# A change to a kernel

A Trainium2 kernel in Tile for eight cores. Each change is traced through the code before it is run; then its result is given, and at the end why.

## The inputs

From the reference program:

~~~python
D_MODEL = 1024
BATCH = 1
SEQ = 256
DEPTH = 2
CHUNK = 64
Q_BLOCK = 128
EPS = 1e-6
A_HEADS = 8
A_NOPE = 64
A_ROPE = 32
A_VDIM = 64
A_QLORA = 256
A_KVLORA = 128
ROPE_THETA = 10000.0
B_HEADS = 4
B_DIM = 64
POOL_WINDOWS = (2, 4, 8, 16)
POOL_CH = 64
A_WIDTH = A_HEADS * A_VDIM
B_WIDTH = B_HEADS * B_DIM
C_WIDTH = len(POOL_WINDOWS) * POOL_CH
D_MIX = A_WIDTH + B_WIDTH + C_WIDTH
A_IN = A_QLORA + A_KVLORA + A_ROPE
B_IN = 3 * B_WIDTH
D_IN = A_IN + B_IN + C_WIDTH
N_GROUPS = 4
EXPERTS_PER_GROUP = 8
TOP_K_INNER = 2
D_EXPERT = 256
kernel_name = 'hybrid_mla_stickbreak_pool_hmoe'
_drawn_inputs = setup_float32
def setup_float32(seed: int = 0) -> dict:
    key = jax.random.key(0)
    ks = jax.random.split(key, 20)
    L, D = DEPTH, D_MODEL
    def nrm(k, shape, fan_in):
        return jax.random.normal(k, shape, jnp.float32) * (fan_in ** -0.5)
    def gain(k, shape):
        return 1.0 + 0.02 * jax.random.normal(k, shape, jnp.float32)
    return {
        'x': jax.random.normal(ks[0], (BATCH, SEQ, D), jnp.float32),
        'norm1_g': gain(ks[1], (L, D)),
        'w_in': nrm(ks[2], (L, D, D_IN), D),
        'q_norm_g': gain(ks[3], (L, A_QLORA)),
        'w_uq': nrm(ks[4], (L, A_QLORA, A_HEADS * (A_NOPE + A_ROPE)), A_QLORA),
        'kv_norm_g': gain(ks[5], (L, A_KVLORA)),
        'w_ukv': nrm(ks[6], (L, A_KVLORA, A_HEADS * (A_NOPE + A_VDIM)), A_KVLORA),
        'pool_w': nrm(ks[7], (L, len(POOL_WINDOWS), POOL_CH, POOL_CH), POOL_CH),
        'pool_scale': gain(ks[8], (L, C_WIDTH)),
        'w_out': nrm(ks[9], (L, D_MIX, D), D_MIX),
        'norm2_g': gain(ks[10], (L, D)),
        'w_group': nrm(ks[11], (L, D, N_GROUPS), D),
        'b_group': 0.01 * jax.random.normal(ks[12], (L, N_GROUPS), jnp.float32),
        'w_expert': nrm(ks[13], (L, D, N_GROUPS * EXPERTS_PER_GROUP), D),
        'b_expert': 0.01 * jax.random.normal(ks[14], (L, N_GROUPS * EXPERTS_PER_GROUP), jnp.float32),
        'w_gate': nrm(ks[15], (L, N_GROUPS, EXPERTS_PER_GROUP, D, D_EXPERT), D),
        'w_up': nrm(ks[16], (L, N_GROUPS, EXPERTS_PER_GROUP, D, D_EXPERT), D),
        'w_down': nrm(ks[17], (L, N_GROUPS, EXPERTS_PER_GROUP, D_EXPERT, D), D_EXPERT),
        'final_g': gain(ks[18], (D,)),
    }
def setup_float32(seed=0):
    import zlib
    import numpy as np
    out = dict(_drawn_inputs(seed))
    spreads = {}
    factors = {'q_norm_g': 8.0, 'kv_norm_g': 2.823, 'b_group': 3.026, 'final_g': 8.481, 'b_expert': 3.218}
    for name, (base, spread) in spreads.items():
        noise = np.random.default_rng([zlib.crc32(name.encode()), seed]).standard_normal(out[name].shape)
        drawn = base * np.exp(spread * noise) if base else spread * noise
        out[name] = __import__('jax').numpy.asarray(drawn.astype(out[name].dtype))
    for name, factor in factors.items():
        out[name] = (out[name] * factor).astype(out[name].dtype)
    return out
def setup_inputs():
    return {k: jnp.asarray(v).astype(jnp.bfloat16) for k, v in setup_float32(0).items()}
~~~

## The kernel

This version passes the check below. Parts that the changes do not touch are left out, as marked.

~~~python
import numpy as np
import concourse.bass as bass
from concourse import mybir
BF = mybir.dt.bfloat16
F16 = mybir.dt.float16
F32 = mybir.dt.float32
U16 = mybir.dt.uint16
ALU = mybir.AluOpType
ACT = mybir.ActivationFunctionType
AX = mybir.AxisListType
ALLC = ("core_a", "core_b", "hbm")
G8 = [list(range(8))]
EPS = 1e-6
BIG = 60000.0
def input_shard_spec():
    return {
        "w_uq": (None, None, ALLC),
        "w_ukv": (None, None, ALLC),
        "w_out": (None, None, ALLC),
        "pool_scale": (None, ALLC),
# ... lines 21 to 28 left out
for _n, _w in (("ident", 128), ("nident", 128), ("ident_big", 128), ("mneg", 128), ("lneg", 128), ("neg8", 128),
               ("utri", 128), ("ones", 128), ("iota1", 32)):
# ... lines 31 to 33 left out
def _consts():
    p = np.arange(128)[:, None]
    c = np.arange(128)[None, :]
    a = np.zeros((128, C16_W), np.float16)
    def put(n, v):
        a[:, C16[n][0]:C16[n][1]] = v
    put("ident", p == c)
# ... lines 41 to 46 left out
    put("ones", 1.0)
    put("iota1", np.arange(1, 33)[None, :])
    es = ((np.arange(1024)[None, :] // 32) == np.arange(32)[:, None]).astype(np.float16)
    wm = np.zeros((4, 128, 384), np.float16)
    for g, w in enumerate((2, 4, 8, 16)):
        t = np.arange(256)
        full = ((t[None, :] - t[:, None] >= 0) & (t[None, :] - t[:, None] < w)) / np.minimum(t + 1.0, w)[None, :]
        full = full - np.eye(256)
        wm[g, :, 0:256] = full[0:128]
        wm[g, :, 256:384] = full[128:256, 128:256]
    pos = np.arange(256, dtype=np.float32)
    inv = 10000.0 ** (-np.arange(0, 32, 2, dtype=np.float32) / 32)
    ang = inv[:, None] * pos[None, :]
    cos, sin = np.cos(ang), np.sin(ang)
    cs64 = np.concatenate([cos, cos, -sin, sin], 0)
    cs = np.concatenate([cs64, cs64], 0).astype(np.float32)
    slot = np.zeros((128, 4), np.float32)
    slot[:, 0] = np.arange(128) % 32 + 1
    f32c = np.concatenate([cs, slot], 1).astype(np.float32)
    mk = np.zeros((2, 2, 256), np.float32)
    t = np.arange(256)
    mk[0, 0] = -BIG * (t < 64)
    mk[1, 0] = -BIG * ((t >= 128) & (t < 192))
    mk[0, 1] = BIG * ((t >= 64) & (t < 128))
    mk[1, 1] = BIG * (t >= 192)
    return a, es, wm, f32c, mk
def kernel(tc, ins, outs):
    nc = tc.nc
    a16, es_np, wm_np, f32_np, mk_np = _consts()
    c16_d = nc.inline_tensor(a16, name="c16")
    es_d = nc.inline_tensor(es_np, name="es")
# ... lines 78 to 84 stand in the diff
    with tc.sbuf_pool(name="cst", bufs=1) as cp, tc.sbuf_pool(name="wk", bufs=1) as wk, tc.sbuf_pool(name="wp", bufs=6) as wp, \
            tc.psum_pool(name="psa", bufs=5) as ppa, tc.psum_pool(name="psb", bufs=3) as ppb:
        def ps(shape=(128, 512), dt=F32):
            return ppa.tile(list(shape), dt, tag="psa", name="psa")
        def psB(shape=(128, 512), dt=F32):
            return ppb.tile(list(shape), dt, tag="psb", name="psb")
        nc.scalar.preload_act_table_set("natural_log_exp_and_others")
# ... lines 92 to 119 stand in the diff
            pw_ = psB()
            for i in range(n):
                nc.tensor.matmul(pw_[:, 0:cols], warm[:, 0:128], warm[:, 0:cols], start=True, stop=True)
        keep_warm(7)
        pid = nc.sync.partition_id()
# ... lines 125 to 131 stand in the diff
        wrf = [cp.tile([128, 36], F32, name=f"wrf{l}") for l in range(2)]
        pw = [cp.tile([64, 32], BF, name=f"pw{l}") for l in range(2)]
        bias = cp.tile([128, 2, 36], BF, name="bias")
# ... lines 135 to 141 stand in the diff
            if len(bulk) >= 4:
                tc.add_manual_dep(d.ins, bulk[-4], SYNC, reason="bulk pacing")
            bulk.append(d.ins.name)
        def load_attn(l):
            w = ins["w_in"][l].rearrange("(k p) c -> p k c", p=128)
            q = nc.sync.dma_start if l == 0 else bdma
            q(out=wA[l][:, :, 256:416], in_=w[:, :, 256:416]) if l == 0 else q(wA[l][:, :, 256:416], w[:, :, 256:416])
            if l == 0:
                nc.sync.dma_start(out=wA[l][:, :, 0:256], in_=w[:, :, 0:256])
            else:
                bdma(wA[l][:, 0:4, 0:256], w[:, 0:4, 0:256])
                bdma(wA[l][:, 4:8, 0:256], w[:, 4:8, 0:256])
            nc.gpsimd.tensor_copy(wA[l][:, :, 416:432], wA[l][:, :, 400:416])
            nc.gpsimd.tensor_copy(wA[l][:, :, 432:448], wA[l][:, :, 384:400])
            for a, b in ((wA[l][:, :, 448:512], w[:, :, bass.ds(hb * 64 + 416, 64)]),
                         (wA[l][:, :, 512:576], w[:, :, bass.ds(hb * 64 + 672, 64)]),
                         (wA[l][:, :, 576:608], w[:, :, bass.ds(pid * 32 + 928, 32)]),
                         (wA[l][:, :, 608:672], w[:, :, bass.ds(hb * 64 + 1184, 64)])):
                if l == 0:
                    nc.sync.dma_start(out=a, in_=b)
# ... lines 162 to 169 stand in the diff
            eng.dma_start(out=wo[l][0:64], in_=o[0:512].rearrange("(r p) d -> p r d", p=64))
            eng.dma_start(out=wo[l][64:96], in_=o[512:768].rearrange("(r p) d -> p r d", p=32))
            eng.dma_start(out=wo[l][96:128], in_=o[768:1024].rearrange("(r p) d -> p r d", p=32))
            eng.dma_start(out=wr[l][:, 0:32], in_=ins["w_expert"][l])
            eng.dma_start(out=wr[l][:, 32:36], in_=ins["w_group"][l])
        def load_moe(l):
            for e in range(4):
                wgu[l][e] = wp.tile([128, 8, 512], BF, tag="wgu", name=f"wgu{l}{e}")
                for hh in range(2):
                    ks = slice(hh * 4, hh * 4 + 4)
                    bdma(wgu[l][e][:, ks, 0:256], ins["w_gate"][l, 0, e].rearrange("(k p) f -> p k f", p=128)[:, ks])
                    bdma(wgu[l][e][:, ks, 256:512], ins["w_up"][l, 0, e].rearrange("(k p) f -> p k f", p=128)[:, ks])
# ... lines 182 to 204 stand in the diff
        load_small2(1, nc.sync)
# ... lines 206 to 212 stand in the diff
        nc.vector.tensor_copy(g1c[:], gp[:, 0:16])
        def act(o, i, f, **kw):
            return nc.scalar.activation(o, i, f, **kw)
        def rsq(o, i, key, scale=1.0, n=128):
            act(o, i, ACT.Ln, bias=epst[key][0:n, :], scale=scale)
# ... lines 218 to 227 stand in the diff
                for kk in range(2):
                    k = 2 * k2 + kk
                    nc.tensor.transpose(tp[:, kk * 256 + t * 128:kk * 256 + t * 128 + 128], xt[:, t, k * 128:(k + 1) * 128], idb[:])
            for kk in range(2):
                k = 2 * k2 + kk
# ... lines 233 to 254 stand in the diff
                nc.vector.tensor_copy(gsl[:, 0:1], g1c[:, bass.ds(pid_v + 8, 1)])
                nc.vector.tensor_copy(gsl[:, 1:2], gcol[:, bass.ds(pid_v + R_G2, 1)])
# ... lines 257 to 268 stand in the diff
            with tc.collective(replica_groups=G8, shared_outs=[dst], sems=1) as cc:
                (recv,) = cc.sems
# ... lines 271 to 291 stand in the diff
                i = 0
                for xx in parts:
                    for k in range(8):
                        nc.tensor.matmul(p[:, 0:256], wA[l][:, k, c0:c0 + 128], xx[:, k, :], start=(i == 0), stop=(i == n - 1))
# ... lines 296 to 371 stand in the diff
            sT = ps()
            nc.tensor.matmul(sT[:, 0:256], kTl[:, 0:128], qTl[:, 0:256], start=True, stop=False, skip_group_check=True)
            nc.tensor.matmul(sT[:, 256:384], kTl[:, 128:256], qTl[:, 128:256], start=False, stop=False, skip_group_check=True)
            ez = wk.tile([128, 384], F32, name="ez")
            lz = wk.tile([128, 384], F32, name="lz")
            sp = wk.tile([128, 384], F16, name="sp")
            az = wk.tile([128, 384], F16, name="az")
            act(ez[:], z[:, 0:384], ACT.Exp, scale=0.125)
# ... lines 380 to 399 stand in the diff
            dT = wk.tile([64, 256], F16, name="dT")
            nc.vector.tensor_copy(dT[:], pd[0:64, 0:256])
            mixed = wk.tile([128, 256], F16, name="mixed")
# ... lines 403 to 418 stand in the diff
                tpx = ps((128, 1024), BF)
                for t in range(2):
                    nc.tensor.transpose(tpx[:, t * 128:t * 128 + 128], xsl[:, t, :], idb[:])
                nc.vector.tensor_copy(xres[0][:], tpx[:, 0:256])
                nc.scalar.copy(xr16[0][:], tpx[:, 0:256])
            prep_late(l)
            pT2 = ps()
            for r in range(8):
# ... lines 427 to 439 stand in the diff
            pK = psB()
            for t in range(2):
                for r in range(8):
                    nc.tensor.matmul(pK[:, t * 128:t * 128 + 128], every[:, r, t * 128:t * 128 + 128], wo[l][:, r, :], start=(r == 0), stop=False)
                nc.tensor.matmul(pK[:, t * 128:t * 128 + 128], xr16[l][:, t * 128:t * 128 + 128], C("ident"), start=False, stop=True)
# ... lines 445 to 452 stand in the diff
            rsq(rt[:], ls[:, :, 36], "1024")
            lg = wk.tile([128, 2, 36], F32, name="lg")
            gm = wk.tile([128, 2], F32, name="gm")
            pen = wk.tile([128, 2, 4], F32, name="pen")
            elm = wk.tile([128, 2, 32], F32, name="elm")
            top = wk.tile([128, 2, 8], F32, name="top")
            for t in range(2):
                nc.vector.scalar_tensor_tensor(lg[:, t, :], ls[:, t, 0:36], rt[:, t:t + 1], bias[:, l, :], ALU.mult, ALU.add)
            nc.vector.tensor_reduce(gm[:], lg[:, :, 32:36], AX.X, ALU.max)
            for t in range(2):
                nc.vector.tensor_scalar(pen[:, t, :], lg[:, t, 32:36], gm[:, t:t + 1], -1e30, ALU.is_lt, ALU.mult)
            nc.vector.tensor_tensor(elm[:].rearrange("p t (g e) -> p t g e", g=4), lg[:, :, 0:32].rearrange("p t (g e) -> p t g e", g=4),
                                    pen[:].unsqueeze(3).broadcast_to([128, 2, 4, 8]), ALU.add)
            for t in range(2):
                nc.vector.max(top[:, t, :], elm[:, t, :])
            sel = wk.tile([128, 2, 32], F16, name="sel")
            nc.vector.tensor_tensor(sel[:], elm[:], top[:, :, 1:2].broadcast_to([128, 2, 32]), ALU.is_ge)
            pc = ps()
            nc.tensor.matmul(pc[:, 0:32], C("utri"), sel[:, 0, :], start=True, stop=True)
            nc.tensor.matmul(pc[:, 32:64], C("utri"), sel[:, 1, :], start=True, stop=False)
            nc.tensor.matmul(pc[:, 32:64], C("ones"), sel[:, 0, :], start=False, stop=True)
            pos = wk.tile([128, 2, 32], F16, name="pos")
            nc.vector.tensor_tensor(pos[:], pc[:, 0:64].rearrange("p (t e) -> p t e", t=2), sel[:], ALU.mult)
            P = wk.tile([128, 2, 4, 32], F16, name="P")
            for t in range(2):
                nc.vector.tensor_tensor(P[:, t], pos[:, t, bass.ds(pid_v * 4, 4)].unsqueeze(2).broadcast_to([128, 4, 32]),
                                        C("iota1").unsqueeze(1).broadcast_to([128, 4, 32]), ALU.is_equal)
# ... lines 480 to 486 left out
            for t in range(2):
                act(ge[:, t, :], lg[:, t, 32:36], ACT.Exp, bias=negm[:, t, 1:2], accum_out=gs[:, t:t + 1])
                act(ee[:, t, :], elm[:, t, :], ACT.Exp, bias=negm[:, t, 0:1])
                last_exp = act(e2[:, t:t + 1], top[:, t, 1:2], ACT.Exp, bias=negm[:, t, 0:1])
            tl = nc.scalar.preload_act_table_set("silu_and_others")
            if tl is not None:
                tc.add_manual_dep(tl.ins, last_exp.ins.name, NOSYNC, reason="table after the exps")
            ts = wk.tile([128, 8, 128], F16, name="ts")
            for h in range(2):
                pg = ps()
# ... lines 497 to 502 left out
                if h == 0:
                    nc.vector.tensor_tensor(ts[:, 0:4, :], pg[:].rearrange("p (r s) -> p r s", r=4),
                                            gs4.unsqueeze(2).broadcast_to([128, 4, 128]), ALU.mult)
                else:
                    for rr in range(4):
                        act(ts[:, 4 + rr, :], pg[:, rr * 128:rr * 128 + 128], ACT.Copy, scale=gs4[:, rr:rr + 1])
            wsum = wk.tile([128, 2], F32, name="wsum")
            nc.vector.scalar_tensor_tensor(wsum[:], e2[:], 1.0, gs[:], ALU.add, ALU.mult)
            nc.vector.reciprocal(wsum[:], wsum[:])
            cmb = wk.tile([128, 2, 32], F32, name="cmb")
            for t in range(2):
                nc.vector.scalar_tensor_tensor(cmb[:, t, :], ee[:, t, :], wsum[:, t:t + 1], sel[:, t, :], ALU.mult, ALU.mult)
            slr = wk.tile([128, 2, 6], BF, name="slr")
            for t in range(2):
                nc.vector.tensor_copy(slr[:, t, 2:6], cmb[:, t, bass.ds(pid_v * 4, 4)])
            nc.vector.tensor_copy(slr[:, :, 0], rt[:])
            nc.vector.tensor_tensor(slr[:, :, 1], rt[:], slr[:, :, 0], ALU.subtract)
            psl = psB()
            for t in range(2):
                nc.tensor.matmul(psl[:, 0:6], P[:, t].rearrange("p e s -> p (e s)"), slr[:, t, :], start=(t == 0), stop=(t == 1))
# ... lines 523 to 529 stand in the diff
            nc.vector.tensor_tensor(rslot[:, 0:1], rslot[:, 1:2], psl[:, 1:2], ALU.add)
            cslot = wk.tile([128, 1], F32, name="cslot")
            for e in range(4):
# ... lines 533 to 539 stand in the diff
            si = act(sil[:], pgu[:, 0:256], ACT.Silu, scale=rslot[:, 0:1])
            tl = nc.scalar.preload_act_table_set("natural_log_exp_and_others")
            if tl is not None:
                tc.add_manual_dep(tl.ins, si.ins.name, NOSYNC, reason="table after silu")
            hid = wk.tile([128, 256], F16, name="hid")
            nc.vector.scalar_tensor_tensor(hid[:], pgu[:, 256:512], cslot[:], sil[:], ALU.mult, ALU.mult)
            def scat(r2):
                pb = psB()
                for rr in range(2):
                    r = 2 * r2 + rr
                    nc.tensor.matmul(pb[:, rr * 256:rr * 256 + 256], es[:, r * 128:r * 128 + 128], posT[:], start=True, stop=True)
                nc.vector.tensor_scalar(PT[:, 2 * r2:2 * r2 + 2, :].rearrange("p r t -> p (r t)"), pb[:], cf[:, 256:257], None, ALU.is_equal)
            scat_mm = []
            ph = ps((128, 1024), F16)
            for f in range(2):
                nc.tensor.transpose(ph[:, f * 128:f * 128 + 128], hid[:, f * 128:f * 128 + 128], C("ident"))
            hT = wk.tile([128, 2, 128], F16, name="hT")
            nc.vector.tensor_copy(hT[:].rearrange("p f s -> p (f s)"), ph[:, 0:256])
            ysl = wk.tile([128, 8, 128], F16, name="ysl")
            for hh in range(2):
                py = ps()
# ... lines 561 to 563 left out
                                         start=(f == 0), stop=(f == 1), tile_position=(0, 32 * e))
                dst = ysl[:, hh * 4:hh * 4 + 4, :].rearrange("p r d -> p (r d)")
                if hh == 0:
                    nc.vector.tensor_copy(dst, py[:])
                else:
                    nc.scalar.copy(dst, py[:])
            gather(rec[:], ysl[:], "R p S f -> S p R f", how="rearrange")
            for r2 in range(4):
                scat(r2)
            pxx = ps()
            for r in range(8):
                nc.tensor.matmul(pxx[:, 0:256], rec[:, r, :], PT[:, r, :], start=(r == 0), stop=(r == 7))
# ... lines 576 to 582 stand in the diff
            if l == 0:
                nc.vector.tensor_scalar_mul(pay[:, 0:256].bitcast(F16), xm[:], gsl[:, 0:1])
            else:
                fx = wk.tile([128, 256], F16, name="fx")
                nc.vector.tensor_scalar_mul(fx[:], xm[:], gsl[:, 3:4])
                pf = ps((128, 1024), F16)
# ... lines 589 to 595 stand in the diff
            gather(nxt[:], pay[:], "R p f -> S p R f")
            if l == 0:
                nc.scalar.copy(xr16[1][:], xm[:])
            ssq = wk.tile([128, 2], F32, name="ssq")
            nc.vector.tensor_reduce(ssq[:], nxt[:, :, 256:260].bitcast(F32).rearrange("p r t -> p t r"), AX.X, ALU.add)
            hi = nxt[:, :, 0:256].bitcast(F16)
        rf = wk.tile([128, 2], F32, name="rf")
        rsq(rf[:], ssq[:], "1", scale=1.0 / 1024)
        ob = xt
        for t in range(2):
            src = nxt[:, :, t * 128:t * 128 + 128].bitcast(F16)
# ... lines 607 to 609 left out
            else:
                act(dst, src, ACT.Copy, scale=rf[:, t:t + 1])
            (nc.sync, nc.scalar)[t].dma_start(out=out[0, t * 128:t * 128 + 128, :], in_=ob[:, t, :])
~~~

## The check

Each version is built for the chip and then run in the instruction-level simulator with its race detector on. The run must end, and the outputs must be finite and agree with the reference within bounds. A version can fail by a data race, a semaphore race, a deadlock, NaN or inf, wrong values, a read of memory that it has not written, or a refusal by the build. The simulator fills memory that was never written with NaN and refuses most reads of bytes that still belong to an earlier tile. Tile gives a tile its slot at its first write; tiles of one tag take their slots in the order in which the code first writes them, while other ready work may be reordered; a deadlock over slots is found when the kernel is built. The race detector takes semaphore waits and drains, with what follows from them, as order. Queue order serves between TensorE's matmuls and transposes, except in the row-tile case below; on another engine it does not order a compute instruction's write after an earlier compute instruction's read, whatever the distance. It also counts as data races, when nothing orders them, two engines on one PSUM bank and 32-partition quadrant, reads included; two matmuls from different row tiles of one tiling mode into one bank and quadrant; and two Pool instructions in which different Q7 cores both read or both write the same 16 partitions, the cores being counted from each operand's start partition. A wait on an engine's compute instruction covers its earlier compute instructions. Most reads of SBUF or PSUM bytes last written under another tensor's name are refused, padding included.

## Change 1, to the kernel above

~~~diff
--- before.py
+++ after.py
@@ -78,7 +78,8 @@
     wm_d = nc.inline_tensor(wm_np, name="wmt")
     f32_d = nc.inline_tensor(f32_np, name="cf32")
     mk_d = nc.inline_tensor(mk_np, name="mkrows")
-    idh_d = nc.inline_tensor(np.eye(128, dtype=np.float16), name="idh")
+    import ml_dtypes
+    idb_d = nc.inline_tensor(np.eye(128).astype(ml_dtypes.bfloat16), name="idb")
     out = outs[0]
     SYNC = mybir.DependencyInfo(mybir.DependencyClass.Sync, mybir.DependencyReason.DATA)
     NOSYNC = mybir.DependencyInfo(mybir.DependencyClass.NoSync, mybir.DependencyReason.DATA)
@@ -92,28 +93,28 @@
         x = ins["x"]
         xt = cp.tile([128, 2, 1024], BF, name="xt")
         xsl = cp.tile([128, 2, 128], BF, name="xsl")
-        idh = cp.tile([128, 128], F16, name="idh")
         idb = cp.tile([128, 128], BF, name="idb")
         c16 = cp.tile([128, C16_W], F16, name="c16")
         es = cp.tile([32, 1024], F16, name="es")
         cf = cp.tile([128, 260], F32, name="cf")
         rows1 = cp.tile([16, 128], BF, name="rows1")
         rows2 = cp.tile([32, 128], BF, name="rows2")
+        rowsq = cp.tile([8, 128], BF, name="rowsq")
         for t in range(2):
             nc.sync.dma_start(out=xt[:, t, :], in_=x[0, t * 128:(t + 1) * 128, :])
-        nc.scalar.dma_start(out=idh[:], in_=idh_d[:, :])
+        nc.scalar.dma_start(out=idb[:], in_=idb_d[:, :])
         nc.scalar.dma_start(out=rows1[:], in_=ins["norm1_g"].rearrange("l (k p) -> (l k) p", p=128))
         warm = cp.tile([128, 512], BF, name="warm")
         nc.vector.memset(warm[:], 0.0)
         onesf = cp.tile([128, 128], F32, name="onesf")
-        e128 = cp.tile([128, 128], F32, name="e128")
-        e256 = cp.tile([128, 128], F32, name="e256")
+        ec = cp.tile([128, 2, 128], BF, name="ec")
         nc.vector.memset(onesf[:], 1.0)
-        nc.vector.memset(rows2[:], 0.0)
-        nc.gpsimd.memset(e128[:], 128 * EPS / 1024)
-        nc.gpsimd.memset(e256[:], 256 * EPS / 1024)
+        nc.gpsimd.memset(ec[:, 0], EPS * 8 / 1024)
+        nc.gpsimd.memset(ec[:, 1], EPS * 16 / 1024)
+        nc.gpsimd.memset(rowsq[:], 0.0)
+        nc.gpsimd.memset(rows2[:], 0.0)
         epst = {}
-        for key, v in (("1", EPS), ("128", 128 * EPS * EPS), ("256", 256 * EPS * EPS), ("1024", 1024 * EPS)):
+        for key, v in (("1", EPS), ("k", EPS * EPS), ("q", 96 * EPS * EPS), ("1024", 1024 * EPS)):
             epst[key] = cp.tile([128, 1], F32, name=f"eps{key}")
             nc.gpsimd.memset(epst[key][:], v)
         def keep_warm(n, cols=512):
@@ -125,7 +126,7 @@
         pid_v = nc.vector.partition_id()
         hb = nc.sync.snap(pid // 2)
         wA = [cp.tile([128, 8, 672], BF, name=f"wA{l}") for l in range(2)]
-        wuq = [cp.tile([128, 2, 96], BF, name=f"wuq{l}") for l in range(2)]
+        wuq = [cp.tile([128, 2, 128], BF, name=f"wuq{l}") for l in range(2)]
         wukv = [cp.tile([128, 128], BF, name=f"wukv{l}") for l in range(2)]
         wo = [cp.tile([128, 8, 128], BF, name=f"wo{l}") for l in range(2)]
         wr = [cp.tile([128, 36], BF, name=f"wr{l}") for l in range(2)]
@@ -135,7 +136,7 @@
         wgu = [[None] * 4 for l in range(2)]
         wd = [cp.tile([128, 4, 2, 1024], BF, name=f"wd{l}") for l in range(2)]
         wmt = cp.tile([128, 384], F16, name="wmt")
-        qk = cp.tile([98, 2, 256], F32, name="qk")
+        qk = [cp.tile([98, 2, 256], (F32, F16)[l], name=f"qk{l}") for l in range(2)]
         bulk = []
         def bdma(o, i):
             d = nc.sync.dma_start(out=o, in_=i)
@@ -162,8 +163,10 @@
                 else:
                     bdma(a, b)
         def load_small(l, eng):
-            eng.dma_start(out=wuq[l][:], in_=ins["w_uq"][l].rearrange("(k p) c -> p k c", p=128))
+            eng.dma_start(out=wuq[l][:, :, 0:96], in_=ins["w_uq"][l].rearrange("(k p) c -> p k c", p=128))
             eng.dma_start(out=wukv[l][:], in_=ins["w_ukv"][l])
+            nc.gpsimd.tensor_copy(wuq[l][:, :, 96:112], wuq[l][:, :, 80:96])
+            nc.gpsimd.tensor_copy(wuq[l][:, :, 112:128], wuq[l][:, :, 64:80])
         def load_small2(l, eng):
             nc.sync.dma_start(out=pw[l][:], in_=ins["pool_w"][l, bass.ds(hb, 1), :, bass.ds((pid % 2) * 32, 32)].rearrange("a c d -> (a c) d"))
             o = ins["w_out"][l]
@@ -182,23 +185,24 @@
             for e in range(4):
                 for f in range(2):
                     bdma(wd[l][:, e, f], ins["w_down"][l, 0, e, f * 128:f * 128 + 128, :])
+        R_G2, R_GQ, R_GK, R_FIN, R_PS = 0, 16, 20, 22, 30
+        nc.scalar.dma_start(out=rowsq[0:4, :], in_=ins["q_norm_g"].rearrange("l (k p) -> (l k) p", p=128))
+        nc.scalar.dma_start(out=rowsq[4:6, :], in_=ins["kv_norm_g"].rearrange("l (k p) -> (l k) p", p=128))
         load_attn(0)
-        nc.gpsimd.dma_start(out=rows2[0:16, :], in_=ins["norm2_g"].rearrange("l (k p) -> (l k) p", p=128))
-        nc.gpsimd.dma_start(out=rows2[16:20, :], in_=ins["q_norm_g"].rearrange("l (k p) -> (l k) p", p=128))
-        nc.gpsimd.dma_start(out=rows2[20:22, :], in_=ins["kv_norm_g"].rearrange("l (k p) -> (l k) p", p=128))
-        nc.gpsimd.dma_start(out=rows2[22:30, :], in_=ins["final_g"].rearrange("(k p) -> k p", p=128))
-        nc.gpsimd.dma_start(out=rows2[30:32, 0:32], in_=ins["pool_scale"][:, :])
-        R_G2, R_GQ, R_GK, R_FIN, R_PS = 0, 16, 20, 22, 30
-        load_small(0, nc.scalar)
-        nc.scalar.dma_start(out=c16[:], in_=c16_d[:, :])
-        nc.scalar.dma_start(out=cf[:], in_=f32_d[:, :])
-        nc.scalar.dma_start(out=qk[96:98], in_=mk_d[:, :, :])
+        nc.sync.dma_start(out=cf[:], in_=f32_d[:, :])
+        load_small(0, nc.sync)
+        nc.sync.dma_start(out=c16[:], in_=c16_d[:, :])
+        nc.sync.dma_start(out=qk[0][96:98], in_=mk_d[:, :, :])
+        nc.sync.dma_start(out=wmt[:], in_=wm_d[bass.ds(hb, 1)].rearrange("a p c -> (a p) c"))
+        nc.sync.dma_start(out=rows2[0:16, :], in_=ins["norm2_g"].rearrange("l (k p) -> (l k) p", p=128))
+        nc.sync.dma_start(out=rows2[22:30, :], in_=ins["final_g"].rearrange("(k p) -> k p", p=128))
+        nc.sync.dma_start(out=rows2[30:32, 0:32], in_=ins["pool_scale"][:, :])
+        load_small2(0, nc.sync)
         nc.sync.dma_start(out=xsl[:], in_=x[0, :, bass.ds(nc.sync.snap(pid * 128), 128)].rearrange("(t p) d -> p t d", p=128))
-        nc.sync.dma_start(out=wmt[:], in_=wm_d[bass.ds(hb, 1)].rearrange("a p c -> (a p) c"))
-        load_small2(0, nc.sync)
-        nc.gpsimd.dma_start(out=bias[:, :, 0:32], in_=ins["b_expert"][:, :].unsqueeze(0).broadcast_to([128, 2, 32]))
-        nc.gpsimd.dma_start(out=bias[:, :, 32:36], in_=ins["b_group"][:, :].unsqueeze(0).broadcast_to([128, 2, 4]))
-        nc.gpsimd.dma_start(out=es[:], in_=es_d[:, :])
+        nc.sync.dma_start(out=bias[:, :, 0:32], in_=ins["b_expert"][:, :].unsqueeze(0).broadcast_to([128, 2, 32]))
+        nc.sync.dma_start(out=bias[:, :, 32:36], in_=ins["b_group"][:, :].unsqueeze(0).broadcast_to([128, 2, 4]))
+        nc.sync.dma_start(out=es[:], in_=es_d[:, :])
+        nc.gpsimd.dma_start(out=qk[1][96:98], in_=mk_d[:, :, :])
         load_moe(0)
         load_attn(1)
         load_small(1, nc.sync)
@@ -206,7 +210,6 @@
         load_moe(1)
         def C(n, rows=128):
             return c16[0:rows, C16[n][0]:C16[n][1]]
-        nc.vector.tensor_copy(idb[:], idh[:])
         gp = ps((128, 1024), BF)
         nc.tensor.transpose(gp[:, 0:16], rows1[:], idb[0:16, 0:16])
         g1c = cp.tile([128, 16], F32, name="g1c")
@@ -218,10 +221,16 @@
             return act(o, o, ACT.Exp, scale=-0.5)
         xg = cp.tile([128, 8, 256], F16, name="xg0")
         x_all = cp.tile([128, 8, 2, 128], F16, name="x_all")
+        nxt = cp.tile([128, 8, 260], U16, name="nxt")
+        nxt_f = wk.tile([128, 1024], F32, name="nxt_f")[:]
         PT = cp.tile([128, 8, 256], F16, name="PT")
         xl = x_all[:].rearrange("p r t d -> p r (t d)")
         ssq = wk.tile([128, 2], F32, name="ssq")
         junk = PT[:, 0:4, :].rearrange("p r t -> p (r t)")
+        act(junk, xt[:, 0, :], ACT.Square, accum_out=ssq[:, 0:1])
+        junk2 = nxt_f
+        nc.gpsimd.tensor_tensor(junk2, xt[:, 1, :], xt[:, 1, :], ALU.mult)
+        nc.vector.tensor_reduce(ssq[:, 1:2], junk2, AX.X, ALU.add)
         for k2 in range(4):
             tp = ps((128, 1024), BF)
             for t in range(2):
@@ -233,22 +242,14 @@
                 src = tp[:, kk * 256:kk * 256 + 256]
                 act(xg[:, k, :], src, ACT.Copy, scale=g1c[:, k:k + 1])
                 nc.vector.scalar_tensor_tensor(xl[:, k, :], src, g1c[:, k:k + 1], xg[:, k, :], ALU.mult, ALU.subtract)
-        for t in range(2):
-            nc.vector.scalar_tensor_tensor(junk, xt[:, t, :], 1.0, xt[:, t, :], ALU.mult, ALU.mult, accum_out=ssq[:, t:t + 1])
-        gp2 = psB((128, 1024), BF)
-        nc.tensor.transpose(gp2[:, 0:32], rows2[:], idb[0:32, 0:32])
         gcol = cp.tile([128, 32], F32, name="gcol")
-        nc.vector.tensor_copy(gcol[:], gp2[:, 0:32])
+        gcq = cp.tile([128, 8], F32, name="gcq")
         g2x = cp.tile([128, 16], F32, name="g2x")
-        wuqf = [cp.tile([128, 2, 128], F32, name=f"wuqf{l}") for l in range(2)]
-        wukvf = [cp.tile([128, 128], F32, name=f"wukvf{l}") for l in range(2)]
         gsl = cp.tile([128, 4], F32, name="gsl")
-        def prep_small(l):
-            for c in range(2):
-                g = gcol[:, R_GQ + 2 * l + c:R_GQ + 2 * l + c + 1]
-                for a, b, s in ((0, 96, 0), (96, 112, 80), (112, 128, 64)):
-                    nc.vector.tensor_scalar(wuqf[l][:, c, a:b], wuq[l][:, c, s:s + b - a], g, 16.0 * 96 ** -0.5, ALU.mult, ALU.mult)
-            nc.vector.tensor_scalar(wukvf[l][:], wukv[l][:], gcol[:, R_GK + l:R_GK + l + 1], 128 ** 0.5, ALU.mult, ALU.mult)
+        def prep_gains():
+            gp2 = psB((128, 1024), BF)
+            nc.tensor.transpose(gp2[:, 0:32], rows2[:], idb[0:32, 0:32])
+            nc.vector.tensor_copy(gcol[:], gp2[:, 0:32])
         def prep_late(l):
             if l == 0:
                 nc.vector.tensor_scalar_mul(g2x[:], gcol[:, R_G2:R_G2 + 16], 32.0)
@@ -257,12 +258,14 @@
                 nc.vector.tensor_copy(gsl[:, 2:3], gcol[:, bass.ds(pid_v + (R_G2 + 8), 1)])
                 nc.vector.tensor_copy(gsl[:, 3:4], gcol[:, bass.ds(pid_v + R_FIN, 1)])
             nc.vector.tensor_scalar(wrf[l][:], wr[l][:], gsl[:, 1 + l:2 + l], 32.0, ALU.mult, ALU.mult)
+        gq_p = psB((128, 1024), BF)
+        nc.tensor.transpose(gq_p[:, 0:8], rowsq[:], idb[0:8, 0:8])
+        nc.vector.tensor_copy(gcq[:], gq_p[:, 0:8])
         xres = [cp.tile([128, 256], F32, name=f"xres{i}") for i in range(2)]
         xr16 = [cp.tile([128, 256], F16, name="xr16")] * 2
         every = cp.tile([128, 8, 256], F16, name="every")
         lg_all = cp.tile([128, 8, 74], F32, name="lg_all")
         rec = cp.tile([128, 8, 128], F16, name="rec")
-        nxt = cp.tile([128, 8, 260], U16, name="nxt")
         va = cp.tile([128, 2, 128], F16, name="va")
         nc.gpsimd.memset(va[:], 1.0)
         def gather(dst, src, pat, how="repeat"):
@@ -271,21 +274,27 @@
                 inc = cc.remote_dma_broadcast_einops(dst, src, remote_sem=recv, **{how: pat})
                 cc.wait_inc(recv, inc, acquire=[dst])
         ones1 = onesf[:, 0:1]
+        onesbb = cp.tile([128, 128], BF, name="onesbb")
+        onesb = onesbb[:, 0:1]
+        nc.gpsimd.memset(onesbb[:], 1.0)
         hi, lo = xg, xl
         xcur = xres[0]
         for l in range(2):
             dg = wk.tile([128, 2, 128], F32, name="dg")
+            dge = wk.tile([128, 2, 128], BF, name="dge")
+            dgef = dge[:].rearrange("p t c -> p (t c)")
+            rbc = wk.tile([128, 256], F32, name="rbc")
+            rt_tok = wk.tile([128, 2], F32, name="rt_tok")
+            csr = wk.tile([64, 256], F32, name="csr")
             def norms():
                 for t in range(2):
-                    nc.vector.tensor_scalar_mul(dg[:, t, :], idh[:], ssq[:, t:t + 1])
+                    nc.vector.tensor_scalar_mul(dg[:, t, :], idb[:], ssq[:, t:t + 1])
+                nc.gpsimd.tensor_copy(dge[:], dg[:])
                 pr_ = psB()
                 nc.tensor.matmul(pr_[:, 0:256], onesf[:], dg[:].rearrange("p t c -> p (t c)"), start=True, stop=True)
                 rsq(rbc[:], pr_[:, 0:256], "1", scale=1.0 / 1024)
+                nc.gpsimd.tensor_tensor(csr[:], cf[0:64, 0:256], rbc[0:64, :], ALU.mult)
                 rsq(rt_tok[:], ssq[:], "1", scale=1.0 / 1024)
-                nc.gpsimd.tensor_tensor(csr[:], cf[0:64, 0:256], rbc[0:64, :], ALU.mult)
-            rbc = wk.tile([128, 256], F32, name="rbc")
-            rt_tok = wk.tile([128, 2], F32, name="rt_tok")
-            csr = wk.tile([64, 256], F32, name="csr")
             def proj(c0, parts, p=None):
                 p = ps() if p is None else p
                 n = 8 * len(parts)
@@ -296,76 +305,67 @@
                         i += 1
                 return p
             both = (hi, lo) if l == 0 else (hi,)
-            dgf = dg[:].rearrange("p t c -> p (t c)")
-            cq = wk.tile([128, 2, 256], F32, name="cq")
-            ckv = wk.tile([128, 256], F32, name="ckv")
-            sq = wk.tile([128, 3, 256], F32, name="sq")
+            qkl = qk[l]
+            ch = wk.tile([128, 3, 256], F16, name="ch")
+            cl = wk.tile([128, 3, 256], F16, name="cl")
+            sq = wk.tile([128, 3, 256], F16, name="sq")
+            def latent(p, c):
+                g = gcq[:, 4 + l:5 + l] if c == 2 else gcq[:, 2 * l + c:2 * l + c + 1]
+                nc.vector.tensor_scalar_mul(ch[:, c, :], p[:, 0:256], g)
+                act(sq[:, c, :], p[:, 0:256], ACT.Square, scale=0.25)
+                if l == 0:
+                    nc.vector.scalar_tensor_tensor(cl[:, c, :], p[:, 0:256], g, ch[:, c, :], ALU.mult, ALU.subtract)
+            cparts = (ch, cl) if l == 0 else (ch,)
             p = proj(256, both)
             if l == 1:
                 norms()
-            nc.vector.tensor_copy(ckv[:], p[:, 0:256])
-            act(sq[:, 2, :], p[:, 0:256], ACT.Square)
-            p4 = proj(384, both)
+            latent(p, 2)
+            p = proj(0, both)
+            latent(p, 0)
             if l == 0:
                 norms()
-                prep_small(0)
+            p = proj(128, both)
+            latent(p, 1)
+            np_ = len(cparts)
+            pkb = ps()
+            nc.tensor.matmul(pkb[0:64, 0:256], C("ones")[:, 0:64], sq[:, 2, :], start=True, stop=False)
+            nc.tensor.matmul(pkb[0:64, 0:256], ec[:, 0, 0:64], dgef, start=False, stop=True)
+            pk = psB()
+            for i, cc_ in enumerate(cparts):
+                nc.tensor.matmul(pk[0:64, 0:256], wukv[l][:, 0:64], cc_[:, 2, :], start=(i == 0), stop=(i == np_ - 1))
+            rkb = wk.tile([64, 256], F32, name="rkb")
+            rsq(rkb[:], pkb[0:64, 0:256], "k", scale=0.125, n=64)
+            nc.vector.tensor_tensor(qkl[0:64, 1, :], pk[0:64, 0:256], rkb[:], ALU.mult)
+            p4 = proj(384, both)
             bqk = wk.tile([128, 2, 256], F16, name="bqk")
             tmpk = wk.tile([64, 256], F32, name="tmpk")
             nc.vector.tensor_tensor(bqk[64:128, 0, :], p4[64:128, 0:256], rbc[64:128, :], ALU.mult)
             nc.vector.tensor_tensor(tmpk[:], p4[0:64, 0:256], csr[:], ALU.mult)
-            nc.vector.tensor_tensor(qk[64:96, 1, :], tmpk[0:32, :], tmpk[32:64, :], ALU.add)
-            pkb = ps()
-            nc.tensor.matmul(pkb[:, 0:256], onesf[:], sq[:, 2, :], start=True, stop=False)
-            nc.tensor.matmul(pkb[:, 0:256], e128[:], dgf, start=False, stop=True)
+            nc.vector.tensor_tensor(qkl[64:96, 1, :], tmpk[0:32, :], tmpk[32:64, :], ALU.add)
+            pqb = ps()
             for c in range(2):
-                p = proj(c * 128, both)
-                nc.vector.tensor_copy(cq[:, c, :], p[:, 0:256])
-                act(sq[:, c, :], p[:, 0:256], ACT.Square)
-            rkb = wk.tile([64, 256], F32, name="rkb")
-            rsq(rkb[:], pkb[0:64, 0:256], "128", n=64)
-            pk = ps()
-            nc.tensor.matmul(pk[0:64, 0:256], wukvf[l][:, 0:64], ckv[:], start=True, stop=True)
-            pv = psB()
-            for t in range(2):
-                nc.tensor.matmul(pv[:, 128 + t:129 + t], sq[:, 2, t * 128:t * 128 + 128], ones1, start=True, stop=False)
-                nc.tensor.matmul(pv[:, 128 + t:129 + t], dg[:, t, :], e128[:, 0:1], start=False, stop=True)
-                nc.tensor.matmul(pv[:, t * 64:t * 64 + 64], ckv[:, t * 128:t * 128 + 128], wukvf[l][:, 64:128], start=True, stop=True)
-            nc.vector.tensor_tensor(qk[0:64, 1, :], pk[0:64, 0:256], rkb[:], ALU.mult)
-            rk = wk.tile([128, 2], F32, name="rk")
-            rsq(rk[:], pv[:, 128:130], "128")
+                nc.tensor.matmul(pqb[:, 0:256], C("ones"), sq[:, c, :], start=(c == 0), stop=False)
+            nc.tensor.matmul(pqb[:, 0:256], ec[:, 1, :], dgef, start=False, stop=True)
             pq = ps()
             for c in range(2):
-                nc.tensor.matmul(pq[:, 0:256], wuqf[l][:, c, :], cq[:, c, :], start=(c == 0), stop=(c == 1))
-            pqb = ps()
-            for c in range(2):
-                nc.tensor.matmul(pqb[:, 0:256], onesf[:], sq[:, c, :], start=(c == 0), stop=False)
-            nc.tensor.matmul(pqb[:, 0:256], e256[:], dgf, start=False, stop=True)
+                for i, cc_ in enumerate(cparts):
+                    nc.tensor.matmul(pq[:, 0:256], wuq[l][:, c, :], cc_[:, c, :], start=(c == 0 and i == 0), stop=(c == 1 and i == np_ - 1))
             rqb = wk.tile([128, 256], F32, name="rqb")
-            rsq(rqb[:], pqb[:, 0:256], "256")
-            for t in range(2):
-                act(va[:, t, 0:64], pv[:, t * 64:t * 64 + 64], ACT.Copy, scale=rk[:, t:t + 1])
+            rsq(rqb[:], pqb[:, 0:256], "q", scale=6.0)
             tmpq = wk.tile([128, 256], F32, name="tmpq")
             csq = wk.tile([128, 256], F32, name="csq")
-            nc.gpsimd.tensor_tensor(csq[64:128, :], cf[64:128, 0:256], rqb[64:128, :], ALU.mult)
-            nc.vector.tensor_tensor(qk[0:64, 0, :], pq[0:64, 0:256], rqb[0:64, :], ALU.mult)
-            nc.vector.tensor_tensor(tmpq[64:128, :], pq[64:128, 0:256], csq[64:128, :], ALU.mult)
-            nc.vector.tensor_tensor(qk[64:96, 0, :], tmpq[64:96, :], tmpq[96:128, :], ALU.add)
+            nc.vector.tensor_tensor(csq[64:128, :], cf[64:128, 0:256], pq[64:128, 0:256], ALU.mult)
+            nc.vector.tensor_tensor(qkl[0:64, 0, :], pq[0:64, 0:256], rqb[0:64, :], ALU.mult)
+            nc.vector.tensor_tensor(tmpq[64:128, :], csq[64:128, :], rqb[64:128, :], ALU.mult)
+            nc.vector.tensor_tensor(qkl[64:96, 0, :], tmpq[64:96, :], tmpq[96:128, :], ALU.add)
             p5 = proj(512, (hi,), psB())
             nc.vector.tensor_tensor(bqk[64:128, 1, :], p5[0:64, 0:256], rbc[0:64, :], ALU.mult)
-            vu = wk.tile([128, 2, 96], F16, name="vu")
-            pvu = psB()
-            for t in range(2):
-                for k in range(8):
-                    nc.tensor.matmul(pvu[:, t * 96:t * 96 + 96], hi[:, k, t * 128:t * 128 + 128], wA[l][:, k, 576:672],
-                                     start=(k == 0), stop=(k == 7))
-            for t in range(2):
-                act(vu[:, t, :], pvu[:, t * 96:t * 96 + 96], ACT.Copy, scale=rt_tok[:, t:t + 1])
             z = psB()
             nc.tensor.matmul(z[:, 0:256], bqk[64:128, 1, 0:128], bqk[64:128, 0, 0:256], start=True, stop=False, skip_group_check=True)
             nc.tensor.matmul(z[:, 256:384], bqk[64:128, 1, 128:256], bqk[64:128, 0, 128:256], start=False, stop=False, skip_group_check=True)
             nc.tensor.matmul(z[:, 0:128], C("ident_big"), C("mneg"), start=False, stop=False, skip_group_check=True)
             nc.tensor.matmul(z[:, 256:384], C("ident_big"), C("mneg"), start=False, stop=True, skip_group_check=True)
-            qTl, kTl = qk[:, 0, :], qk[:, 1, :]
+            qTl, kTl = qkl[:, 0, :], qkl[:, 1, :]
             sc = ps()
             nc.tensor.matmul(sc[:, 0:128], qTl[:, 0:128], kTl[:, 0:128], start=True, stop=True)
             nc.tensor.matmul(sc[:, 128:384], qTl[:, 128:256], kTl[:, 0:256], start=True, stop=True)
@@ -380,20 +380,39 @@
             nc.vector.tensor_scalar_min(ez[:], ez[:], float(2.0 ** 60))
             act(lz[:], ez[:], ACT.Ln, bias=1.0)
             mx = wk.tile([128, 2], F32, name="mx")
-            dgm = wk.tile([128, 2, 128], F32, name="dgm")
+            dgm = wk.tile([128, 2, 128], BF, name="dgm")
             for t in range(2):
                 a, b = ((0, 128), (128, 384))[t]
                 nc.vector.tensor_reduce(mx[:, t:t + 1], sc[:, a:b], AX.X, ALU.max)
                 nc.vector.tensor_scalar_mul(dgm[:, t, :], C("nident"), mx[:, t:t + 1])
             dgmf = dgm[:].rearrange("p t c -> p (t c)")
-            nc.tensor.matmul(sT[:, 0:256], onesf[:], dgmf, start=False, stop=False, skip_group_check=True)
-            nc.tensor.matmul(sT[:, 256:384], onesf[:], dgmf[:, 128:256], start=False, stop=True, skip_group_check=True)
+            pv = ps()
+            for t in range(2):
+                nc.tensor.matmul(pv[:, 128 + t:129 + t], sq[:, 2, t * 128:t * 128 + 128], C("ones")[:, 0:1], start=True, stop=False)
+                nc.tensor.matmul(pv[:, 128 + t:129 + t], dge[:, t, :], ec[:, 0, 0:1], start=False, stop=True)
+                for i, cc_ in enumerate(cparts):
+                    nc.tensor.matmul(pv[:, t * 64:t * 64 + 64], cc_[:, 2, t * 128:t * 128 + 128], wukv[l][:, 64:128], start=(i == 0), stop=(i == np_ - 1))
+            rk = wk.tile([128, 2], F32, name="rk")
+            rsq(rk[:], pv[:, 128:130], "k", scale=0.125)
+            vu = wk.tile([128, 2, 96], F16, name="vu")
+            pvu = psB()
+            for t in range(2):
+                for k in range(8):
+                    nc.tensor.matmul(pvu[:, t * 96:t * 96 + 96], hi[:, k, t * 128:t * 128 + 128], wA[l][:, k, 576:672],
+                                     start=(k == 0), stop=(k == 7))
+            for t in range(2):
+                nc.vector.tensor_scalar_mul(va[:, t, 0:64], pv[:, t * 64:t * 64 + 64], rk[:, t:t + 1])
+            nc.tensor.matmul(sT[:, 0:256], onesbb[:], dgmf, start=False, stop=False, skip_group_check=True)
+            nc.tensor.matmul(sT[:, 256:384], onesbb[:], dgmf[:, 128:256], start=False, stop=True, skip_group_check=True)
             pT = wk.tile([128, 384], F16, name="pT")
             act(pT[:], sT[:, 0:384], ACT.Exp)
+            for t in range(2):
+                act(vu[:, t, :], pvu[:, t * 96:t * 96 + 96], ACT.Copy, scale=rt_tok[:, t:t + 1])
             nc.vector.scalar_tensor_tensor(sp[:], z[:, 0:384], 0.125, lz[:], ALU.mult, ALU.max)
             nc.tensor.matmul(z[:, 0:256], C("lneg"), sp[:, 0:256], start=False, stop=False, skip_group_check=True)
             nc.tensor.matmul(z[:, 256:384], C("lneg"), sp[:, 256:384], start=False, stop=False, skip_group_check=True)
             nc.tensor.matmul(z[:, 128:256], C("neg8"), sp[:, 256:384], start=False, stop=True, skip_group_check=True)
+            act(az[:], z[:, 0:384], ACT.Exp, scale=0.125)
             pd = psB()
             nc.tensor.matmul(pd[0:64, 0:256], vu[:, 0, 32:96], wmt[:, 0:256], start=True, stop=False)
             nc.tensor.matmul(pd[0:64, 128:256], vu[:, 1, 32:96], wmt[:, 256:384], start=False, stop=True)
@@ -403,16 +422,15 @@
             pya = ps()
             nc.tensor.matmul(pya[:, 0:256], va[:, 0, :], pT[:, 0:256], start=True, stop=False)
             nc.tensor.matmul(pya[:, 128:256], va[:, 1, :], pT[:, 256:384], start=False, stop=True)
-            act(az[:], z[:, 0:384], ACT.Exp, scale=0.125)
+            if l == 0:
+                prep_gains()
             pyc = psB()
             nc.tensor.matmul(pyc[0:32, 0:256], pw[l][:], dT[:], start=True, stop=True)
-            rden = wk.tile([64, 256], F32, name="rden")
-            nc.vector.reciprocal(rden[:], pya[64:128, 0:256])
-            nc.vector.tensor_tensor(mixed[0:64, :], pya[0:64, 0:256], rden[:], ALU.mult)
-            nc.vector.tensor_scalar_mul(mixed[96:128, :], pyc[0:32, 0:256], gcol[0:32, R_PS + l:R_PS + l + 1])
             pyb = psB()
             nc.tensor.matmul(pyb[0:32, 0:256], vu[:, 0, 0:32], az[:, 0:256], start=True, stop=False)
             nc.tensor.matmul(pyb[0:32, 128:256], vu[:, 1, 0:32], az[:, 256:384], start=False, stop=True)
+            nc.vector.tensor_tensor(mixed[0:64, :], pya[0:64, 0:256], pya[64:128, 0:256], ALU.divide)
+            nc.vector.tensor_scalar_mul(mixed[96:128, :], pyc[0:32, 0:256], gcol[0:32, R_PS + l:R_PS + l + 1])
             nc.vector.tensor_copy(mixed[64:96, :], pyb[0:32, 0:256])
             gather(every[:], mixed[:], "R p f -> S p R f")
             if l == 0:
@@ -427,13 +445,13 @@
                 nc.tensor.matmul(pT2[:, 0:256], wo[l][:, r, :], every[:, r, :], start=(r == 0), stop=(r == 7))
             xn = xres[1]
             nc.vector.tensor_tensor(xn[:], pT2[:, 0:256], xcur[:], ALU.add)
-            sqx = wk.tile([128, 256], F32, name="sqx")
+            sqx = wk.tile([128, 256], BF, name="sqx")
             act(sqx[:], xn[:], ACT.Square)
             plg = ps()
             for t in range(2):
                 nc.tensor.matmul(plg[:, t * 37:t * 37 + 36], xn[:, t * 128:t * 128 + 128], wrf[l][:], start=True, stop=True)
             for t in range(2):
-                nc.tensor.matmul(plg[:, t * 37 + 36:t * 37 + 37], sqx[:, t * 128:t * 128 + 128], ones1, start=True, stop=True)
+                nc.tensor.matmul(plg[:, t * 37 + 36:t * 37 + 37], sqx[:, t * 128:t * 128 + 128], onesb, start=True, stop=True)
             lgs = wk.tile([128, 74], F32, name="lgs")
             nc.vector.tensor_copy(lgs[:], plg[:, 0:74])
             gather(lg_all[:], lgs[:], "R p f -> S p R f")
@@ -445,8 +463,6 @@
             xk = wk.tile([128, 2, 128], F16, name="xk")
             nc.scalar.copy(xk[:].rearrange("p t d -> p (t d)"), pK[:, 0:256])
             gather(x_all[:].rearrange("p r t d -> p r (t d)"), xk[:].rearrange("p t d -> p (t d)"), "R p f -> S p R f")
-            if l == 0:
-                prep_small(1)
             ls = wk.tile([128, 2, 37], F32, name="ls")
             nc.vector.tensor_reduce(ls[:].rearrange("p t c -> p (t c)"), lg_all[:].rearrange("p r c -> p c r"), AX.X, ALU.add)
             rt = wk.tile([128, 2], F32, name="rt")
@@ -523,7 +539,7 @@
             pgu = ps()
             for k in range(8):
                 for e in range(4):
-                    nc.tensor.matmul(pgu[32 * e:32 * e + 32, :], ts[:, k, 32 * e:32 * e + 32], wgu[l][e][:, k, :], start=(k == 0), stop=(k == 7),
+                    last_gu = nc.tensor.matmul(pgu[32 * e:32 * e + 32, :], ts[:, k, 32 * e:32 * e + 32], wgu[l][e][:, k, :], start=(k == 0), stop=(k == 7),
                                      tile_position=(0, 32 * e))
             rslot = wk.tile([128, 2], F32, name="rslot")
             nc.vector.tensor_copy(rslot[:, 1:2], psl[:, 0:1])
@@ -533,7 +549,8 @@
                 nc.vector.tensor_tensor(cslot[32 * e:32 * e + 32, :], rslot[32 * e:32 * e + 32, 0:1], psl[32 * e:32 * e + 32, 2 + e:3 + e], ALU.mult)
             pp2 = psB((128, 1024), F16)
             for t in range(2):
-                nc.tensor.transpose(pp2[0:32, t * 128:t * 128 + 128], pos[:, t, :], C("ident"))
+                tt = nc.tensor.transpose(pp2[0:32, t * 128:t * 128 + 128], pos[:, t, :], C("ident"))
+                tc.add_manual_dep(tt.ins, last_gu.ins.name, NOSYNC, reason="after the experts' first product")
             posT = wk.tile([32, 256], F16, name="posT")
             nc.vector.tensor_copy(posT[:], pp2[0:32, 0:256])
             sil = wk.tile([128, 256], F32, name="sil")
@@ -576,7 +593,7 @@
             xm = xres[0]
             nc.vector.tensor_tensor(xm[:], pxx[:, 0:256], xn[:], ALU.add)
             xcur = xm
-            sqy = wk.tile([128, 256], F32, name="sqy")
+            sqy = wk.tile([128, 256], BF, name="sqy")
             act(sqy[:], xm[:], ACT.Square)
             pay = wk.tile([128, 260], U16, name="pay")
             pq2 = ps()
@@ -589,7 +606,7 @@
                 for t in range(2):
                     nc.tensor.transpose(pf[:, t * 128:t * 128 + 128], fx[:, t * 128:t * 128 + 128], C("ident"))
             for t in range(2):
-                nc.tensor.matmul(pq2[:, t:t + 1], sqy[:, t * 128:t * 128 + 128], ones1, start=True, stop=True)
+                nc.tensor.matmul(pq2[:, t:t + 1], sqy[:, t * 128:t * 128 + 128], onesb, start=True, stop=True)
             if l == 1:
                 nc.vector.tensor_copy(pay[:, 0:256].bitcast(F16), pf[:, 0:256])
             nc.vector.tensor_copy(pay[:, 256:260].bitcast(F32), pq2[:, 0:2])
~~~

### Trace

1. Hunks in order.
- Constants: `idh_d` becomes bf16 `idb_d`. `rowsq` [8,128] is new, `e128`/`e256` become bf16 `ec`, and the eps keys become "k" and "q".
- `wuq` widens to 128 columns, `qk` becomes a list (F32, F16), and `load_small` gains two Pool copies.
- DMAs move from Pool and Activation to SP. `qk[1][96:98]` is loaded from Pool.
- `nxt` moves up. `nxt_f` is new, and the squares of x go to ScalarE and Pool.
- `prep_small` is dropped, `prep_gains` is delayed, and `gcq` is new.
- `onesbb`, `dge`, `latent`, `ch`, `cl` are new and `sq` is F16. The q, k and v products are reordered over tags psa and psb.
- `dgm` becomes BF, `pv`/`pvu` move later, `az` moves earlier, and `rden` is replaced by a divide.
- `sqx` and `sqy` become BF, and `tt` gets a NOSYNC edge after `last_gu`.

2. Is every new byte written before it is read? `rowsq` is zeroed whole, then rows 0:4 and 4:6 are loaded, and the transpose reads rows 0:8. `rows2` is zeroed whole on Pool. Rows 16:22 are no longer loaded, but `gcol` is read only at R_G2, R_FIN and R_PS in the printed lines. `wuq` columns 0:96 come by DMA, and 96:112 and 112:128 by copies from 80:96 and 64:80. That is the removed `wuqf` map. All 128 columns are written.

3. May `qk[1][96:98]` (F16) be loaded from F32 `mk_d`? This is a casting DMA, and it is issued by `nc.gpsimd.dma_start`. The Trainium skill's DMA page ties casts to that queue. 60000 is a multiple of 32, so it is exact in fp16. `qk[0]` is F32 and comes from SP without a cast.

4. Do the norm scales agree? For kv, `sq` holds p²/16, and `ec[:,0]` is 8·EPS/1024. Times 0.125 gives sum p²/128 + EPS·ssq/1024, plus EPS². The old form had 128 times this inside the root and `128 ** 0.5` in the weight, so it agrees. For q, 6·(sum p²/16 + 16·EPS·ssq/1024) + 96·EPS² is 96·(sum p²/256 + ...). Its inverse root carries 96^-0.5, where the old weight carried 16·96^-0.5 over a sum 256 times larger. Equal.

5. Is precision a threat? On layer 0 `ch + cl` keeps the rounding remainder, while layer 1 uses `ch` alone. `sq` errors average over 128 or 256 terms. bf16 `dgm` shifts all keys of one query by the same rounded maximum, and the ones columns of `va` form the denominator from the same `pT`, so the rounding cancels. `sqx` in bf16 moves only the common factor `rt` slightly. Nothing large appears.

6. Are matmul operands paired legally? F32 meets F32 in `onesf`×`dg` and in layer 0's `qk`. All other new pairs are 16-bit, among them `wukv` BF with `ch` F16, as `wA` BF with `xg` F16 was already; `C("ones")` with `sq`; `ec` with `dge`; `onesbb` with `dgm`; `onesb` with `sqx`. Outputs are F32 PSUM.

7. Does a start flag in `pv` destroy a sum? For t=0, column 128 gets start then stop. Columns 0:64 then start and stop. For t=1, column 129 starts, which clears bits of the bank and not data, and the t=0 groups are already closed. `pv` is a different bank from the still open `sT` and `z`. Sound.

8. Can slots lock? psa first writes run p, p, p, pkb, p4, pqb, pq, sc, sT, pv, pya. With five slots, pv needs a free one, such as p4's, freed by the `bqk` and `tmpk` products, which do not depend on pv. No holder waits on a later tile. The NOSYNC edge runs from `last_gu` to later transposes, in code order, so it makes no cycle.

9. Of the Pool instructions, the new `dge` and the new square into `nxt_f` cover partitions 0–127, and `csr`, which is only moved, starts at 0. The one at 64:128, `csq`, leaves Pool for VectorE, where it reads `cf` in SBUF and `pq` in PSUM, a single PSUM input. Cores line up with partitions.

10. Space: gone are `idh`, `wuqf`, `wukvf`, `cq`, `ckv`, `rden` and halves of `sq`, `dgm`, `sqx`, `sqy`. Added are `nxt_f` 4096 bytes, `ch`/`cl` 3072, `qk1` 1024 and small tiles. The total falls.

11. What does the softmax division read? The removed lines were `nc.vector.reciprocal(rden[:], pya[64:128, 0:256])` and a product of `pya[0:64]` with `rden`, one PSUM input each. The new line is `nc.vector.tensor_tensor(mixed[0:64, :], pya[0:64, 0:256], pya[64:128, 0:256], ALU.divide)`. `pya = ps()` comes from `ppa`, a PSUM pool. Both tensor inputs are therefore PSUM, partitions 0:64 and 64:128 of one bank. The second is a [64,256] tensor, not a [P,1] pointer scalar, so the exception does not apply.

12. Is that operand pair allowed? The PSUM page of the Trainium skill says a VectorE instruction may take at most one tensor input from PSUM, and that with two the second reads as zeros without an error. The denominator would then be 0 and `mixed[0:64]` would be inf or NaN in both layers. Other printed lines keep to the rule: `rslot[:, 1:2]` is copied out of `psl` before being added to `psl[:, 1:2]`. The divide runs unconditionally at l=0 and l=1, with static addresses visible to a build check.

13. Weighing: steps 2 to 10 close. The divide breaks an operand rule on every schedule. A build that checks operands meets it first and refuses. If the build lets it through, a simulator that models the zeros would likely show inf, and one that does not would let the operand pair pass. The Trainium skill does not say which tool checks this pair. The forecast is a refusal of the two-PSUM-input divide, with non-finite values second.

Verdict before the run: the build refuses it (chance of passing: 20 in 100).

### Result

The version was refused by the build.

~~~text
AssertionError: tensor_tensor: in0 and in1 cannot both be in PSUM; an instruction reads at most one non-scalar input from PSUM (copy one to SBUF first)
~~~

## Trying a fix

Steps 11 and 12 already found this fault. The message names in0 and in1 of a tensor_tensor, both in PSUM: they are `pya[0:64, 0:256]` and `pya[64:128, 0:256]` of the new ALU.divide into `mixed[0:64, :]`. One of the two must reach SBUF first.

~~~diff
--- before.py
+++ after.py
@@ -430,5 +430,7 @@
             nc.tensor.matmul(pyb[0:32, 0:256], vu[:, 0, 0:32], az[:, 0:256], start=True, stop=False)
             nc.tensor.matmul(pyb[0:32, 128:256], vu[:, 1, 0:32], az[:, 256:384], start=False, stop=True)
-            nc.vector.tensor_tensor(mixed[0:64, :], pya[0:64, 0:256], pya[64:128, 0:256], ALU.divide)
+            rden = wk.tile([64, 256], F32, name="rden")
+            nc.vector.reciprocal(rden[:], pya[64:128, 0:256])
+            nc.vector.tensor_tensor(mixed[0:64, :], pya[0:64, 0:256], rden[:], ALU.mult)
             nc.vector.tensor_scalar_mul(mixed[96:128, :], pyc[0:32, 0:256], gcol[0:32, R_PS + l:R_PS + l + 1])
             nc.vector.tensor_copy(mixed[64:96, :], pyb[0:32, 0:256])
~~~

The reciprocal and the product each read one PSUM tensor, and both forms were built before the change, so the refusal goes. `rden` adds back 1024 bytes per partition, less than the change freed. The other printed two-tensor VectorE lines pair PSUM with SBUF. What remains is what the refusal hid: rounding of `ch`, `dgm` and `sqx` on the router's choices, the Pool copies within `wuq`, or a race in the moved products. Chance of passing: 77 in 100.

The patched version passed the check.

The run confirms the cause and that none of the risks listed in the forecast fails the check; the patched version was not run on a chip. For the check the patch cures the fault, giving up only the fused divide. The forecast says that the other two-tensor VectorE lines "pair PSUM with SBUF"; some read two SBUF tensors, such as `tmpk[0:32, :]` with `tmpk[32:64, :]`. No other printed line needs mending.

## Why change 1 failed

A VectorE instruction may take at most one tensor input from PSUM. The rule is stated by the builder, which asserts it while the instruction is made, and by the PSUM page of the Trainium skill. Before the change the SBUF tile `rden` from `wk` protected these lines: the reciprocal and the product each read one tensor from PSUM.

On a chip. The build refuses this version, so no program exists and nothing reaches a chip.

The trace in hindsight. The forecast before the run was right. Step 12 decided the case, resting on step 11, which traced both operands to the `ppa` pool. Step 10 holds, and the space it counts as freed leaves room for `rden` in the patched version. Step 13 left open whether the build checks this pair; the result settles that it does.

To carry over. When two VectorE instructions are fused into one `tensor_tensor`, trace both tensor inputs to their pools: a removed SBUF intermediate may leave two PSUM inputs, and at most one is allowed.
